# A change to a kernel

A Trainium2 kernel in raw Bass. Each change is traced through the code before it is run; then its result is given, and at the end why.

## The inputs

From the reference program:

~~~python
D_MODEL = 1024
BATCH = 1
SEQ = 512
DEPTH = 2
DA_HEADS = 8
DA_HEAD_DIM = 64
DA_WIDTH = DA_HEADS * 2 * DA_HEAD_DIM
SSD_WIDTH = D_MODEL
SSD_HEAD_DIM = 64
SSD_HEADS = SSD_WIDTH // SSD_HEAD_DIM
SSD_GROUPS = 2
SSD_STATE = 128
SSD_CONV = 4
SSD_CHUNK = 128
SSD_CONV_DIM = SSD_WIDTH + 2 * SSD_GROUPS * SSD_STATE
SW_HEADS = 16
SW_KV_HEADS = 2
SW_GQ = SW_HEADS // SW_KV_HEADS
SW_HEAD_DIM = 64
SW_WIDTH = SW_HEADS * SW_HEAD_DIM
SW_KV_WIDTH = SW_KV_HEADS * SW_HEAD_DIM
WINDOW = 128
Q_BLOCK = 128
EPS = 1e-5
N_EVEN = (DEPTH + 1) // 2
N_ODD = DEPTH // 2
EVEN_IN = 4 * DA_WIDTH + SSD_WIDTH + SSD_CONV_DIM + SSD_HEADS
EVEN_SPLITS = [DA_WIDTH, 2 * DA_WIDTH, 3 * DA_WIDTH, 4 * DA_WIDTH,
               4 * DA_WIDTH + SSD_WIDTH, 4 * DA_WIDTH + SSD_WIDTH + SSD_CONV_DIM]
ODD_IN = 2 * SW_WIDTH + 2 * SW_KV_WIDTH
ODD_SPLITS = [SW_WIDTH, SW_WIDTH + SW_KV_WIDTH, SW_WIDTH + 2 * SW_KV_WIDTH]
DEPTH_2 = 1
HEAD_DIM = 64
SB_HEADS = 4
DSA_HEADS = 4
NSA_HEADS = 4
def setup_inputs(seed=0):
    out = dict(first_inputs(seed))
    for name, value in second_inputs(seed + 1).items():
        if name != "x":
            out[name + "_2"] = value
    return out
def setup_inputs(seed=0):
    import zlib
    import numpy as np
    out = dict(_drawn_inputs(seed))
    spreads = {}
    factors = {'conv_b_a': 2.788,
     'ssd_norm_a': 3.955,
     'lambda_q1_a': 8.0,
     'lambda_k1_a': 8.0,
     'lambda_k2_a': 2.8,
     'subln_a': 6.812,
     'norm_c': 7.126,
     'b_in_c': 4.336,
     'cmp_pos_k_2': 8.0,
     'cmp_pos_v_2': 3.475,
     'norm_mem_q_2': 8.0,
     'norm_mem_kv_2': 6.816,
     'sinks_c': 4.913,
     'norm_ffn_2': 8.0}
    for name, (base, spread) in spreads.items():
        noise = np.random.default_rng([zlib.crc32(name.encode()), seed]).standard_normal(out[name].shape)
        drawn = base * np.exp(spread * noise) if base else spread * noise
        out[name] = __import__('jax').numpy.asarray(drawn.astype(out[name].dtype))
    for name, factor in factors.items():
        out[name] = (out[name] * factor).astype(out[name].dtype)
    return out
~~~

## The kernel

This version passes the check below. Parts that the changes do not touch are left out, as marked.

~~~python
import math
from contextlib import ExitStack
import concourse.bass as bass
import numpy as np
from concourse import mybir
F32 = mybir.dt.float32
F32R = mybir.dt.float32r
ALU = mybir.AluOpType
ACT = mybir.ActivationFunctionType
AXX = mybir.AxisListType.X
P = 128
D = 1024
S = 512
NT = S // P
# ... lines 15 to 23 left out
NFF = FF // P
N_CMP = 31
EPS_A = 1e-5
# ... lines 27 to 62 left out
def build(nc, w_dram, x_dram, mem_dram, const_dram, cols_dram, rows_dram, big_dram, out_dram):
    ctx = ExitStack()
    with ctx:
# ... lines 66 to 96 left out
        ps = ctx.enter_context(nc.psum_tensor("ps", [P, 8, 512], F32))
# ... lines 98 to 126 left out
        ss = small[:, 0:64]
        ms = small[:, 64:128]
# ... lines 129 to 140 left out
        def stream(sp, n_cut):
            end = min(cut_before[0] + n_cut + RAW, N_UNITS)
            for u in range(issued[0], end):
                if u >= RAW:
                    sp.wait_ge(lo_ready, u - RAW + 1)
                sp.dma_start(raw[:, u % RAW, :], w_dram[u]).then_inc(raw_loaded[u % RAW], 16)
            issued[0] = max(issued[0], end)
# ... lines 148 to 168 left out
                def _(sp):
                    for s in old_sems:
                        sp.sem_clear(s)
                    for p in parts:
                        p.sync(sp)
                    stream(sp, n_cut)
                    for p in parts:
                        p.store(sp)
                @block.tensor
                def _(pe):
                    for p in parts:
                        for _ in p.pe(pe) or ():
                            pass
                @block.scalar
                def _(act):
                    for p in parts:
                        for _ in p.act(act) or ():
                            pass
                @block.vector
                def _(dve):
                    for p in parts:
                        for _ in p.dve(dve) or ():
                            pass
                @block.gpsimd
                def _(pool):
                    for p in parts:
                        p.pool(pool)
            end_stage(n_cut)
        def end_stage(n_cut):
            cut_before[0] += n_cut
            first_unit[0] = cut_before[0] - 1
            for s in old_sems:
                nc.release_semaphore(s)
            old_sems.clear()
        class Part:
            cuts = 0
            def sync(self, sp):
                pass
            def store(self, sp):
                pass
            def pe(self, pe):
                pass
            def act(self, act):
                pass
            def dve(self, dve):
                pass
            def pool(self, pool):
                pass
# ... lines 217 to 220 left out
        tables_loaded = sem("tables_loaded")
# ... lines 222 to 224 left out
        class Setup(Part):
            def sync(self, sp):
                for t in range(NT):
                    sp.dma_start(x[:, t, :], x_dram[t * P:(t + 1) * P, :]).then_inc(x_tile[t], 16)
            def act(self, act):
                act.dma_start(consts[:, 0:P], const_dram[:, 0:P]).then_inc(const_loaded, 16)
                act.dma_start(cols[:, :], cols_dram).then_inc(small_loaded, 16)
                act.dma_start(rows[:, :], rows_dram.partition_broadcast(P)).then_inc(small_loaded, 16)
            def pe(self, pe):
                pe.wait_ge(const_loaded, 16)
            def dve(self, dve):
                dve.memset(neg_half, -0.5).then_inc(setup_chain, 1)
            def pool(self, pool):
                pool.wait_ge(setup_chain, 1)
        class Lambda(Part):
            def act(self, act):
                act.wait_ge(lam_dots, 2)
                act.activation(small[:, 334:336], small[:, 332:334], ACT.Exp).then_inc(lam_exps, 1)
                act.activation(small[:, 336:352], row("a_log"), ACT.Exp).then_inc(lam_exps, 1)
                act.wait_ge(tables_loaded, 16)
            def dve(self, dve):
# ... lines 246 to 256 left out
                   .then_inc(setup_chain, 1)
# ... lines 258 to 263 stand in the diff
                    sem(tag + n) for n in ("_squared", "_mean", "_rooted", "_scaled", "_turned", "_out_hi", "_out_lo"))
                self.src, self.nt, self.eps, self.gain, self.xs, self.ready = src, nt, eps, gain, xs, ready
                self.first, self.tables, self.after = first, tables, after
                self.n_tok = nt * P
                self.cuts = 0 if first is None else 1
                if after:
                    after.after = self
            def act(self, act):
                for t in range(self.nt):
                    if self.ready:
                        act.wait_ge(*self.ready(t))
                    act.activation(self.xs[:, t, :], self.src[:, t, :], ACT.Square, scale=D ** -0.5,
                                   accum_out=ss[:, t:t + 1])\
                       .then_inc(self.squared, 1)
                yield
                if self.tables:
                    act.dma_start(consts[:, P:], const_dram[:, P:]).then_inc(tables_loaded, 16)
# ... lines 281 to 287 left out
            def add_eps(self, dve, t):
                dve.wait_ge(self.squared, t + 1)
                dve.tensor_scalar(ms[:, t:t + 1], ss[:, t:t + 1], self.eps, None, ALU.add).then_inc(self.mean, 1)
# ... lines 291 to 294 left out
            def beside(self, dve, t, half):
# ... lines 296 to 317 left out
            def pool(self, pool):
                for t in range(self.nt):
                    pool.wait_ge(self.mean, t + 1)
                    pool.tensor_tensor(rs[:, t:t + 1], ms[:, t:t + 1], neg_half[:, 0:1], ALU.pow)\
                        .then_inc(self.rooted, 1)
# ... lines 323 to 331 left out
        class Projection(Part):
            def __init__(self, tag, stage, jobs, outs, nt=NT, banks=(0, 1, 2, 3, 4, 5, 6, 7), norm=None, low="dve", beside=None):
                self.done, self.out_act, self.out_dve = sem(tag + "_done"), sem(tag + "_out_act"), sem(tag + "_out_dve")
# ... lines 335 to 341 left out
                self.norm, self.low, self.beside = norm, low, beside
                self.widths, self.last_unit = [], []
                u = 0
                for job in jobs:
# ... lines 346 to 348 left out
                        self.last_unit.append(u - 1)
# ... lines 350 to 355 stand in the diff
                    who = self.outs[j][0]
                    n = sum(o[0] == who for o in self.outs[:j + 1])
                    pe.wait_ge(self.out_act if who == "act" else self.out_dve, n)
            def pe(self, pe):
                u, i, n_tok = self.u0, 0, self.nt * P
                for job in self.jobs:
                    if job[0] == "F":
                        self.emptied(pe, i)
                        w = unit(pe, u)
                        for k in range(KD):
                            if self.norm and i == 0:
                                pe.wait_ge(self.norm.out_lo, k + 1)
# ... lines 368 to 373 left out
                        z.then_inc(self.done, 1)
# ... lines 375 to 381 left out
                    for k in range(KD):
                        if k % bk == 0:
                            w = unit(pe, u)
                        for t in range(self.nt):
# ... lines 386 to 390 left out
                            if k == KD - 1:
                                z.then_inc(self.done, 1)
# ... lines 393 to 396 left out
            def act(self, act):
                for f in range(self.n + 1):
                    if f < self.n:
                        cut_high(act, self.u0 + f + 1)
                    for i, (who, what, dst, arg) in enumerate(self.outs):
                        if who != "act" or self.last_unit[i] != f - 1:
                            continue
                        act.wait_ge(self.done, i + 1)
# ... lines 405 to 442 left out
            def pool(self, pool):
                if self.low == "pool":
                    for f in range(1, self.n + 1):
                        cut_low(pool, self.u0 + f)
        class Combine(Part):
            def __init__(self, tag, stage, y, nk, x_back=0, before=None):
                self.done, self.out_dve = sem(tag + "_done"), sem(tag + "_out_dve")
                self.u0, self.y, self.nk, self.x_back, self.before = START[stage], y, nk, x_back, before
                self.cuts = nk - 1
                self.after = None
            def ready(self, t):
                return self.out_dve, 2 * t + 2
            def act(self, act):
                for k in range(1, self.nk):
                    cut_high(act, self.u0 + k)
# ... lines 458 to 493 left out
        class Turn(Part):
            def __init__(self, tag, src, dst, nk, gain=None, gate=None):
                self.turned, self.silued, self.gated, self.out_hi, self.out_lo = (
                    sem(tag + n) for n in ("_turned", "_silued", "_gated", "_out_hi", "_out_lo"))
                self.src, self.dst, self.nk, self.gate, self.silus_issued = src, dst, nk, gate, False
                self.gain = gain or (lambda k: 1.0)
            def pe(self, pe):
                for k in range(self.nk):
                    for t in range(NT):
                        last = pe.transpose(ps[:, k, t * P:(t + 1) * P], self.src(t, k), ident)
                    last.then_inc(self.turned, 1)
# ... lines 505 to 531 left out
            def pool(self, pool):
                for k in range(self.nk if self.gate else 0):
                    pool.wait_ge(self.out_hi, k + 1)
                    pool.tensor_tensor(self.dst(k)[1], self.gate(k), self.dst(k)[0].bitcast(F32),
                                       ALU.subtract).then_inc(self.out_lo, 1)
# ... lines 537 to 542 stand in the diff
            NS = 2
            NP = 4
            LAG = 3 if maps == 2 else 4
            NPT = LAG - 1
            fills = fill.n if fill else 0
            def first_turn(step):
                return min(step, n) * fill.pe_turns // n
# ... lines 550 to 559 left out
            scored, maxed, expd, mixed, turned, pT_out, valued, out_done, dve_chain, esunk, squared = (
                sem(tag + "_" + m) for m in names)
            def score(i, m):
                return ps[:, (i % NS) * maps + m, 0:units[i]["w"]]
            def prob(i, m):
                a = ((i % NP) * maps + m) * 512
                return scr[:, a:a + units[i]["w"]]
            def pT(i):
                a = (i % NPT) * 512
                return big_row[:, a:a + 512] if maps == 2 else scr[:, 2048 + a:2560 + a]
            def stat(first, i, m=None):
# ... lines 571 to 590 stand in the diff
                    for step in range(n + LAG):
                        if step < n:
                            i, u = step, units[step]
                            if i >= NS:
                                pe.wait_ge(expd if u["mask"] is None else maxed, i - NS + 1)
                            for m in range(maps):
# ... lines 597 to 600 left out
                        if 2 <= step < n + 2:
                            i, u = step - 2, units[step - 2]
                            pe.wait_ge(mixed if maps == 2 else expd, i + 1)
# ... lines 604 to 609 left out
                        if step >= LAG:
# ... lines 611 to 617 left out
                                                 u["v"][b], start=b == 0, stop=b == nb - 1)
# ... lines 619 to 626 stand in the diff
                    for step in range(n + (LAG + 2 if squares else 2)):
# ... lines 628 to 649 left out
                        if squares and step >= LAG + 2:
                            i, u = step - LAG - 2, units[step - LAG - 2]
                            act.wait_ge(out_done, i + 1)
                            if i:
                                act.wait_ge(squared, i)
                            act.activation(junk[:, :], u["out"], ACT.Square, accum_out=squares(i))\
# ... lines 656 to 663 stand in the diff
                    def beside_turns(step):
                        return (min(step + 1, n) * lead.turns // n - min(step, n) * lead.turns // n) if lead else 0
                    if lead:
                        next(beside)
# ... lines 668 to 716 left out
                    for _ in filler or ():
# ... lines 718 to 724 stand in the diff
            NP = min(4, (4096 - 2 * width) // (2 * width))
# ... lines 726 to 728 left out
            fills = fill.n if fill else 0
            def first_turn(step):
                return min(step, fill.span or n) * fill.pe_turns // (fill.span or n)
# ... lines 732 to 738 left out
                sem(tag + "_" + m) for m in names)
# ... lines 740 to 748 left out
            def stat(first, i, m=None):
# ... lines 750 to 769 stand in the diff
                    for step in range(n + LAG):
                        if step < n:
                            i, u = step, units[step]
                            if i >= NS:
                                pe.wait_ge(expd if u["mask"] is None else maxed, i - NS + 1)
# ... lines 775 to 809 left out
                        if joint:
                            for _ in range(pe_turns(step, 1)):
# ... lines 812 to 819 stand in the diff
                    for step in range(n + 2):
                        if rest and step in (3, 5):
                            rest.later_act(act, 11 + (step - 3) // 2)
                        for _ in range(turns(step)):
                            next(filler, None)
                        for g, heads_g in enumerate(groups):
# ... lines 826 to 838 left out
                            if step < n:
                                i, u = step, units[step]
                                act.wait_ge(maxed, i + 1)
                                for m in heads_g:
# ... lines 843 to 845 left out
                                    whole = u["mask"] is None
# ... lines 847 to 849 left out
                                if g == ng - 1:
# ... lines 851 to 858 stand in the diff
                    def beside_turns(step):
                        return lead.rounds(step + 1) - lead.rounds(step) if lead else 0
                    if lead:
                        next(beside)
# ... lines 863 to 866 left out
                    for step in range(n + LAG + 1):
# ... lines 868 to 904 left out
                        if fill and step == 0:
                            fill.prepare(dve)
                        for _ in range(turns(step)):
                            next(filler, None)
                        for _ in range(beside_turns(step)):
                            next(beside, None)
                    for _ in filler or ():
# ... lines 912 to 918 stand in the diff
        qT, kT, gT = part(Q, [8, S]), part(K, [8, S]), part(G, [8, S])
        v_tok, z_tok = part(V, [NT, D]), part(Z, [NT, D])
        xbc = part(XBC, [12, S])
        dt_T = small[:, 400:912]
        jobs = [("F",)] * 16 + [("T", 512, 2)] * 4 + [("F",)]
        outs = [("act" if j % 2 == 0 else "dve", "copy", qT[:, j, :], 0.125 * 2.0 ** (j + 1)) for j in range(8)]
        outs += [("act" if j % 2 == 0 else "dve", "copy", kT[:, j, :], 1.0) for j in range(8)]
        for tok, what in ((v_tok, "copy"), (z_tok, "silu")):
            for c in range(2):
                for t in range(NT):
                    who = "act" if what == "silu" or t % 2 == 0 else "dve"
# ... lines 930 to 936 stand in the diff
        fill_a = Projection("in_a2", "in_a2", [("F",)] * 12, outs, banks=(6, 7), low="pool")
        fill_g = Projection("in_a3", "in_a3", [("F",)] * 8, [("dve", "gate", gT[:, j, :], 1.0) for j in range(8)],
                            banks=(2, 3), low="pool")
        tanhed = sem("tanhed")
        units = []
        for h in range(DA_H):
            for t in range(NT):
                w = (t + 1) * P
                units.append(dict(q=[token(qT[m * 64:m * 64 + 64, h, :], t) for m in range(2)],
                                  k=[kT[m * 64:m * 64 + 64, h, 0:w] for m in range(2)], w=w,
# ... lines 947 to 953 stand in the diff
        sl_mean, sl_rooted, sl_scaled, silu_done = (
            sem(m) for m in ("sl_mean", "sl_rooted", "sl_scaled", "silu_done"))
# ... lines 956 to 958 left out
        class GateFill(Part):
            cuts = fill_g.n
# ... lines 961 to 965 left out
            def act_turn(self, act):
# ... lines 967 to 970 left out
                if j >= 0:
                    act.wait_ge(fill_g.done, j + 1)
                    act.activation(gate_a[:, j, :], fill_g.bank(j, S), ACT.Tanh, scale=0.5).then_inc(tanhed, 1)
            def dve_turn(self, dve, j):
                dve.wait_ge(tanhed, j + 1)
                dve.scalar_tensor_tensor(gate_a[:, j, :], gate_a[:, j, :], 1.0, fill_g.bank(j, S), ALU.add, ALU.mult)\
                   .then_inc(fill_g.out_dve, 1)
            started_pe, turns_act = False, 0
        gates = GateFill()
# ... lines 980 to 986 stand in the diff
            def act(self, act):
# ... lines 988 to 992 left out
                gates.act_turn(act)
                for j in range(12):
                    act.activation(xbc[:, j, :], xbc[:, j, :], ACT.Silu).then_inc(silu_done, 1)
            def pool(self, pool):
                pool.wait_ge(sl_mean, 1)
                for t in range(NT):
                    pool.tensor_tensor(rs[:, t * 8:t * 8 + 8], ms[:, t * 8:t * 8 + 8], neg_half[:, 0:8], ALU.pow)\
                        .then_inc(sl_rooted, 1)
                cut_low(pool, fill_g.u0 + 1)
            def scale(self, eng, t):
                eng.wait_ge(sl_rooted, t + 1)
                ya_t = heads_a[:, t * 8:t * 8 + 8, :]
                eng.tensor_tensor(ya_t, ya_t, rs[:, t * 8:t * 8 + 8].unsqueeze(2).broadcast_to([P, 8, P]),
                                  ALU.mult).then_inc(sl_scaled, 1)
            def dve(self, dve):
                v, nabs, relu = small[:, 720:784], small[:, 784:848], small[:, 848:912]
# ... lines 1009 to 1015 stand in the diff
                dve.tensor_scalar(relu, v, 0.0, None, ALU.max).then_inc(dt_chain, 1)
                for t in range(NT):
                    self.scale(dve, t)
                dve.wait_ge(dt_ln, 1)
                dve.wait_ge(dt_chain, 2)
# ... lines 1021 to 1035 left out
        def times_dt(eng, t, done):
            eng.tensor_tensor(xdt[:, t, :].rearrange("p (h d) -> p h d", h=SSD_H),
                              xs_tok[:, t, :].rearrange("p (h d) -> p h d", h=SSD_H),
                              dtv[:, t * 16:(t + 1) * 16].unsqueeze(2).broadcast_to([P, SSD_H, SSD_P]),
                              ALU.mult).then_inc(done, 1)
# ... lines 1041 to 1120 left out
            def pool(self, pool):
                cut_low(pool, fill_g.u0 + 2)
                pool.wait_ge(xs_out_act, 4)
                pool.wait_ge(xs_out_dve, 4)
                times_dt(pool, NT - 1, xdt_pool)
                cut_low(pool, fill_g.u0 + 3)
# ... lines 1127 to 1425 left out
            def pool(self, pool):
                for k in range(8):
                    if k == 4:
                        pool.wait_ge(gs_mean, 1)
                        pool.tensor_tensor(rs[:, 0:8], ms[:, 0:8], neg_half[:, 0:8], ALU.pow).then_inc(gs_rooted, 1)
                    pool.wait_ge(self.ya_hi_out, k + 1)
                    pool.tensor_tensor(h_lo[:, k, :], gate_a[:, k, :], h_hi[:, k, :].bitcast(F32),
                                       ALU.subtract).then_inc(self.ya_lo_out, 1)
        out_a = OutA()
        norm_c = Norm("norm_c", x, NT, EPS_A, "norm_c", part(12288, [NT, D]), out_a.ready,
# ... lines 1436 to 1445 left out
        jobs = [("F",)] * 10
        outs = [("dve", "bias", k_once, (col("bk"), 1.0)), ("dve", "bias", v_once, (col("bv"), 1.0))]
# ... lines 1448 to 1451 left out
        class Stacks:
# ... lines 1453 to 1455 left out
            def later_act(self, act, f):
                i = f - 2
                if i == 0 or 2 <= i < 10:
                    whole, _, hi = self.source(i)
                    act.wait_ge(in_c.out_dve, i + 1)
# ... lines 1461 to 1477 left out
            def later(self, dve, f):
                i = f - 2
                if i == 0 or 2 <= i < 10:
                    whole, lo, hi = self.source(i)
                    dve.wait_ge(c_hi, 2 if i == 0 else 2 * i)
                    for m, r in enumerate(HALVES):
                        dve.tensor_tensor(lo[r, :], whole[r, :], hi[r, m, :].bitcast(F32), ALU.subtract)\
                           .then_inc(c_lo, 1)
        stacks = Stacks()
        in_c = Projection("in_c", "in_c", jobs, outs, banks=(0, 1, 2, 3, 4, 5, 6), norm=norm_c, beside=stacks)
        class KeyCopies(Part):
            def act(self, act):
                act.wait_ge(values_turned, 1)
                act.activation(v_tok, ps[:, 7, :].rearrange("p (t d) -> p t d", t=NT), ACT.Copy)
            def pe(self, pe):
                pe.wait_ge(norm_c.out_lo, 8)
                pe.wait_ge(in_c.out_dve, 2)
                for t in range(NT):
# ... lines 1496 to 1503 stand in the diff
        units = []
        for h in range(0, SW_H, 2):
            kv = h // 8
            for t in range(NT):
                lo = max(t - 1, 0) * P
                w = (t + 1) * P - lo
                units.append(dict(q=[token(q_stack[:, h + m, :], t) for m in range(2)],
                                  halves=[half[:, kv, lo:lo + w] for half in (k_his, k_los)], w=w,
                                  ready=(queries_c, 32 * (h // 2 + 1)),
                                  mask=const("sw")[:, 2 * P - w:],
# ... lines 1514 to 1516 left out
# ... lines 1517 to 1523 stand in the diff
        out_c = Combine("out_c", "out_c", lambda k: (h_hi[:, k, :], h_lo[:, k, :]), 8, before=turn_c)
        class RowNorm(Part):
            def __init__(self, tag, eps, after, loads, store=False):
                self.squared, self.mean, self.rooted, self.scaled = (
                    sem(tag + m) for m in ("_squared", "_mean", "_rooted", "_scaled"))
                self.eps, self.storing, self.before, self.loads = eps, store, after, loads
                after.after = self
            def act(self, act):
                for t in range(NT):
                    act.wait_ge(*self.before.ready(t))
                    act.activation(scr[:, t * D:(t + 1) * D], x[:, t, :], ACT.Square, scale=D ** -0.5,
                                   accum_out=ss[:, 32 + t:33 + t])\
                       .then_inc(self.squared, 1)
            def pool(self, pool):
                for t in range(NT):
                    pool.wait_ge(self.mean, t + 1)
                    pool.tensor_tensor(rs[:, 32 + t:33 + t], ms[:, 32 + t:33 + t], neg_half[:, 0:1], ALU.pow)\
                        .then_inc(self.rooted, 1)
# ... lines 1542 to 1545 left out
            def add_eps(self, dve, t):
                dve.wait_ge(self.squared, t + 1)
                dve.tensor_scalar(ms[:, 32 + t:33 + t], ss[:, 32 + t:33 + t], self.eps, None, ALU.add)\
                   .then_inc(self.mean, 1)
            def beside(self, dve, t, half):
# ... lines 1551 to 1556 left out
            def dve(self, dve):
                self.add_eps(dve, NT - 1)
                self.scale(dve, NT - 1)
            def store(self, sp):
                if self.storing:
                    for t in range(NT):
                        sp.wait_ge(self.scaled, t + 1)
                        sp.dma_start(out_dram[t * P:(t + 1) * P, :], x[:, t, :]).then_inc(stored, 16)
                    sp.wait_ge(stored, 16 * NT)
        class TwoNorms(Norm):
            def __init__(self, tag, eps_x, eps, gain, xs, after, first):
                super().__init__(tag, x, NT, eps, gain, xs, after.ready, first=first, after=after)
                self.weighted, self.squared_x, self.eps_in, self.both, self.root_x, self.x_out = (
                    sem(tag + m) for m in ("_weighted", "_squared_x", "_eps_in", "_both", "_root_x", "_x_out"))
                self.eps_x = eps_x
# ... lines 1572 to 1590 left out
            def pool(self, pool):
                for t in range(NT):
                    pool.wait_ge(self.both, t + 1)
                    pool.tensor_tensor(rs[:, t:t + 1], ms[:, t:t + 1], neg_half[:, 0:1], ALU.pow)\
                        .then_inc(self.rooted, 1)
                pool.wait_ge(self.mean, 1)
                pool.tensor_tensor(rs[:, 32:36], ms[:, 32:36], neg_half[:, 0:4], ALU.pow).then_inc(self.root_x, 1)
# ... lines 1598 to 1650 left out
        class Mixer(Part):
# ... lines 1652 to 1739 left out
            def dve(self, dve):
                for f in range(self.n + 1):
# ... lines 1742 to 1744 left out
                    if 0 <= j < N_ROPE:
                        dve.wait_ge(self.done, j + 1)
# ... lines 1747 to 1754 left out
                    elif 0 <= j < N_FT and j % 2 == 0:
                        dve.wait_ge(self.done, j + 1)
# ... lines 1757 to 1761 left out
                for t in range(NT):
                    dve.wait_ge(self.done, N_FT + t + 1)
# ... lines 1764 to 1775 left out
        fill_m2 = Projection("in_m2", "in_m2", [("F",)] * 10,
# ... lines 1777 to 1785 left out
        sb_masks, sb_sum_of, sb_hi = (sem(m) for m in ("sb_masks", "sb_sum_of", "sb_hi"))
# ... lines 1787 to 1801 stand in the diff
                        next(filler)
# ... lines 1803 to 1836 left out
                for h in range(4):
# ... lines 1838 to 1840 left out
                    fill_unit()
# ... lines 1842 to 1849 stand in the diff
                        act.wait_ge(sb_z, 4 * h + 4)
# ... lines 1851 to 1873 left out
                for h in range(4):
# ... lines 1875 to 1878 left out
                    if h < 3:
                        exponential(h + 1)
                        logarithm(h + 1)
# ... lines 1882 to 1889 stand in the diff
                        dve.wait_ge(sb_sum, 4 * (h - 1))
# ... lines 1891 to 1909 left out
                for h in range(4):
# ... lines 1911 to 1915 left out
                    if h < 3:
# ... lines 1917 to 1923 stand in the diff
        ix_scored, ix_relu, ix_sum, ix_top, ix_sel, gate_m2 = (
            sem(m) for m in ("ix_scored", "ix_relu", "ix_sum", "ix_top", "ix_sel", "gate_m2"))
        fill_m3 = Projection("in_m3", "in_m3", [("F",)] * 14,
                             [("act", "tanh", gm[:, 10 + j, :], 0.5) for j in range(14)], banks=(6, 7), low="pool")
# ... lines 1928 to 1953 left out
        class Selection:
# ... lines 1955 to 1959 left out
            def sync(self, sp):
                sp.dma_start(mem_x, mem_dram.rearrange("(t p) d -> p t d", p=P)).then_inc(mem_loaded, 16)
                sp.dma_start(big_row[:, :], big_dram[1, :].partition_broadcast(P)).then_inc(big_loaded, 16)
            def pool(self, pool, fill):
                for f in range(1, fill.n + 1):
                    cut_low(pool, fill.u0 + f)
                    if f == 7:
                        make_blocks(pool)
# ... lines 1968 to 2026 left out
        units = []
# ... lines 2028 to 2094 left out
        class GatesThenBlocks(Part):
            n = cuts = fill_m3.n + Compression.n
            u0, blocks, rest = fill_m3.u0, Compression(), 12
# ... lines 2098 to 2100 left out
            def pe(self, pe):
                yield from fill_m3.pe(pe)
                for _ in range(self.rest):
                    yield
                yield from self.blocks.pe(pe)
            def act(self, act):
                gate_turns = fill_m3.act(act)
                for _ in range(fill_m3.n):
                    next(gate_turns)
                    yield
                for _ in gate_turns:
                    pass
                yield from self.blocks.act(act)
            def dve(self, dve):
                for _ in range(fill_m3.n):
                    yield
                yield from self.blocks.dve(dve)
        for t in range(NT):
            w = (t + 1) * P
            for h in (0, 2):
                units.append(dict(q=[token(ft[r, h // 2, :], t) for r in HALVES], k=[ft[r, 6, 0:w] for r in HALVES],
                                  w=w, mask=selected(t) if t else const("causal")[:, S - w:S], slope=[1.0, 1.0],
                                  v=[[tv[:, b, 256:320]] * 2 for b in range(t + 1)],
# ... lines 2124 to 2130 stand in the diff
            sem(m) for m in cs_names)
# ... lines 2132 to 2142 left out
        fill_kv = Projection(
            "mem_kv", "mem_kv", [("F",)] * 2 + [("T", 256, 4)],
# ... lines 2145 to 2156 stand in the diff
                        next(filler)
# ... lines 2158 to 2173 left out
                for t in range(NT):
                    last = pe.matmul(ps[:, 2 + t // 2, t % 2 * 256:(t % 2 + 1) * 256],
                                     cs_turned_p[:, t * P:(t + 1) * P], vc_diag, start=True, stop=True)
                    if t % 2:
# ... lines 2178 to 2185 stand in the diff
                act.activation(cs_flat, cs_flat, ACT.Exp).then_inc(cs_exp, 1)
                next(filler)
                for _ in norm:
                    pass
                act.wait_ge(cs_turned, 1)
# ... lines 2191 to 2201 stand in the diff
                    ins.then_inc(cs_chain, 1)
# ... lines 2203 to 2210 left out
                norm = norm_kv.dve(dve)
# ... lines 2212 to 2223 left out
                filler = fill_kv.dve(dve)
                next(filler)
                next(filler)
                for i in range(2):
                    dve.wait_ge(cs_valued, i + 1)
                    dve.tensor_tensor(o_abc[:, 2 * i:2 * i + 2, 512:768], ps[:, 2 + i, :].rearrange("p (t d) -> p t d", t=2),
# ... lines 2230 to 2236 stand in the diff
                      lambda k: (o_parts[0][:, k, :], o_parts[1][:, k, :]), 6)
# ... lines 2238 to 2241 left out
        class Up(Part):
            cuts, nk = 6, 8
# ... lines 2244 to 2318 left out
        fill_q = Projection("mem_q2", "mem_q2", [("F",)], [("dve", "copy", mem_q[:, 1, :], 0.125)], banks=(6, 7))
        fill_q.span, fill_q.starts = 3, (0, KD - 1)
        units = []
        for h in (0, 2):
            for t in range(NT):
                units.append(dict(q=[token(mem_q[r, h // 2, :], t) for r in HALVES],
                                  k=[mem_kT[r, h // 2, :] for r in HALVES], w=2 * P, mask=None,
                                  v=[[mem_v[:, b, (h + m) * 64:(h + m + 1) * 64] for m in range(2)] for b in range(2)],
# ... lines 2327 to 2333 stand in the diff
                          before=turn_m)
# ... lines 2335 to 2339 left out
        class FeedForward(Part):
            done, silu, prod, hi, lo = (sem(m) for m in ("ff_done", "ff_silu", "ff_prod", "ff_hi", "ff_lo"))
            cuts = 2 * NFF
            u0 = START["ffn_in"]
            def pe(self, pe):
                for i in range(2 * NFF):
# ... lines 2346 to 2355 left out
                    z.then_inc(self.done, 1)
            def act(self, act):
                for j in range(NFF + 1):
                    if j < NFF:
                        cut_high(act, self.u0 + 2 * j + 1)
                        act.wait_ge(self.done, 2 * j + 1)
# ... lines 2362 to 2368 left out
            def dve(self, dve):
                for j in range(NFF + 1):
                    if j < NFF:
                        cut_low(dve, self.u0 + 2 * j + 1)
                        cut_low(dve, self.u0 + 2 * j + 2)
                        dve.wait_ge(self.done, 2 * j + 2)
# ... lines 2375 to 2424 left out
    stream = []
# ... lines 2426 to 2490 left out
        [tiles(a["norm_a"][0]), tiles(a["norm_c"][0]), tiles(a["norm_mix_2"][0]), tiles(a["norm_mem_q_2"][0]),
         tiles(a["norm_mem_kv_2"][0]), tiles(a["norm_ffn_2"][0]), tiles(a["ssd_norm_a"][0]), tiles(a["subln_a"][0]),
         conv_w, tiles(a["conv_b_a"][0]), tiles(bc[0:1024]),
         tiles(bc[1024:1280]), pos,
         tiles(bc[1280:2304]), a["cmp_w2_k_2"][0], a["cmp_w2_k_2"][0], a["cmp_w2_v_2"][0]], 1))
# ... lines 2496 to 2509 left out
~~~

## The check

Each version is built for the chip and then run in the instruction-level simulator with its race detector on. The run must end, and the outputs must be finite and agree with the reference within bounds. A version can fail by a data race, a semaphore race, a deadlock, NaN or inf, wrong values, a read of memory that it has not written, or a refusal by the build. The simulator fills memory that was never written with NaN and refuses most reads of bytes that still belong to an earlier tile. The race detector takes semaphore waits and drains, with what follows from them, as order. Queue order serves between TensorE's matmuls and transposes, except in the row-tile case below; on another engine it does not order a compute instruction's write after an earlier compute instruction's read, whatever the distance. It also counts as data races, when nothing orders them, two engines on one PSUM bank and 32-partition quadrant, reads included; two matmuls from different row tiles of one tiling mode into one bank and quadrant; and two Pool instructions in which different Q7 cores both read or both write the same 16 partitions, the cores being counted from each operand's start partition. A wait on an engine's compute instruction covers its earlier compute instructions. Most reads of SBUF or PSUM bytes last written under another tensor's name are refused, padding included.

## Change 1, to the kernel above

~~~diff
--- before.py
+++ after.py
@@ -258,6 +258,9 @@
                 dve.wait_ge(setup_chain, 4)
                 dve.tensor_scalar(neg_lam, small[:, 352:353], LAMBDA_INIT, -1.0, ALU.add, ALU.mult)\
                    .then_inc(sub_ready, 1)
+                dve.wait_ge(tables_loaded, 16)
+            def pe(self, pe):
+                pe.wait_ge(tables_loaded, 16)
         class Norm(Part):
             def __init__(self, tag, src, nt, eps, gain, xs, ready=None, first=None, tables=False, after=None):
                 (self.squared, self.mean, self.rooted, self.scaled, self.turned, self.out_hi, self.out_lo) = (
@@ -350,6 +353,11 @@
                 assert u == self.n and len(self.widths) == len(outs), (tag, u, self.n)
             def bank(self, i, n):
                 return ps[:, self.banks[i % len(self.banks)], 0:n]
+            def all_read(self, pe):
+                for who, done in (("act", self.out_act), ("dve", self.out_dve)):
+                    n = sum(o[0] == who for o in self.outs)
+                    if n:
+                        pe.wait_ge(done, n)
             def emptied(self, pe, i):
                 j = i - len(self.banks)
                 if j >= 0:
@@ -537,6 +545,11 @@
             def wait_bank(self, pe, b):
                 if b < self.nk:
                     pe.wait_ge(self.gated if self.gate else self.out_lo, b + 1)
+        class Emptied(Part):
+            def __init__(self, projection):
+                self.projection = projection
+            def pe(self, pe):
+                self.projection.all_read(pe)
         def attend(tag, units, maps=1, fill=None, squares=None, lead=None):
             n = len(units)
             t_bank, nb_t, o_bank, nb_o = (2, 2, 4, 2) if maps == 1 else (4, 1, 5, 1)
@@ -571,20 +584,17 @@
                 a = first + (2 * (i % 4) if maps == 2 else i % 8)
                 return small[:, a:a + maps] if m is None else small[:, a + m:a + m + 1]
             NMAX, DEN, RDEN, ESINK, RATIO = 300, 308, 316, 324, 354
-            with nc.Block() as block:
-                @block.sync
-                def _(sp):
+            class Attention(Part):
+                cuts = fills
+                def sync(self, sp):
                     if lead:
                         lead.sync(sp)
-                    stream(sp, fills)
-                @block.gpsimd
-                def _(pool):
+                def pool(self, pool):
                     if lead:
                         lead.pool(pool, fill)
                     elif fill:
                         fill.pool(pool)
-                @block.tensor
-                def _(pe):
+                def pe(self, pe):
                     filler = fill.pe(pe) if fill else None
                     if lead:
                         lead.pe(pe, filler)
@@ -619,8 +629,7 @@
                             last.then_inc(valued, 1)
                     for _ in filler or ():
                         pass
-                @block.scalar
-                def _(act):
+                def act(self, act):
                     filler = fill.act(act) if fill else None
                     if lead:
                         lead.act(act, filler)
@@ -656,8 +665,7 @@
                                .then_inc(squared, 1)
                     for _ in filler or ():
                         pass
-                @block.vector
-                def _(dve):
+                def dve(self, dve):
                     links = [0]
                     filler = fill.dve(dve) if fill else None
                     beside = lead.dve(dve, filler) if lead else None
@@ -718,7 +726,7 @@
                         pass
                     for _ in beside or ():
                         pass
-            end_stage(fills)
+            return Attention()
         def attend_pairs(tag, units, width, fill=None, lead=None, rest=None):
             n = len(units)
             NS, LAG = 2, 3
@@ -750,20 +758,17 @@
                 a = first + 2 * (i % 4)
                 return small[:, a:a + 2] if m is None else small[:, a + m:a + m + 1]
             NMAX, DEN, RDEN, ESINK = 300, 308, 316, 324
-            with nc.Block() as block:
-                @block.sync
-                def _(sp):
+            class Pairs(Part):
+                cuts = fills
+                def sync(self, sp):
                     if lead:
                         lead.sync(sp)
-                    stream(sp, fills)
-                @block.gpsimd
-                def _(pool):
+                def pool(self, pool):
                     if lead:
                         lead.pool(pool, fill)
                     elif fill:
                         fill.pool(pool)
-                @block.tensor
-                def _(pe):
+                def pe(self, pe):
                     filler = fill.pe(pe) if fill else None
                     if lead:
                         lead.pe(pe, filler)
@@ -812,8 +817,7 @@
                                 next(filler, None)
                     for _ in filler or ():
                         pass
-                @block.scalar
-                def _(act):
+                def act(self, act):
                     filler = fill.act(act) if fill else None
                     if lead:
                         lead.act(act, filler)
@@ -851,8 +855,7 @@
                                     last.then_inc(expd, 1)
                     for _ in filler or ():
                         pass
-                @block.vector
-                def _(dve):
+                def dve(self, dve):
                     links = [0]
                     filler = fill.dve(dve) if fill else None
                     beside = lead.dve(dve, filler) if lead else None
@@ -912,7 +915,7 @@
                         pass
                     for _ in beside or ():
                         pass
-            end_stage(fills)
+            return Pairs()
         def token(ap, t):
             return ap[:, t * P:(t + 1) * P]
         Q, K, V, G, Z, XBC = 0, 4096, 8192, 12288, 16384, 20480
@@ -930,7 +933,7 @@
                     outs.append((who, what, tok[:, t, c * 512:(c + 1) * 512], 1.0))
         outs += [("dve", "copy", dt_T[:, :], 1.0)]
         norm_a = Norm("norm_a", x, NT, EPS_A, "norm_a", part(G, [NT, D]), lambda t: (x_tile[t], 16), first=0, tables=True)
-        run(Setup(), norm_a, Projection("in_a", "in_a", jobs, outs, norm=norm_a), Lambda())
+        first_projection = Projection("in_a", "in_a", jobs, outs, norm=norm_a)
         y_a = x
         conv_chain = sem("conv_chain")
         outs = [("dve", "conv", xbc[:, j, :], (4 * j, j, conv_chain)) for j in range(12)]
@@ -947,7 +950,7 @@
                                   mask=const("alibi")[:, S - w:S], slope=2.0 ** -(h + 1),
                                   v=[v_tok[:, b, h * P:(h + 1) * P] for b in range(t + 1)], dv=P,
                                   out=y_a[:, t, h * P:(h + 1) * P]))
-        attend("da", units, maps=2, fill=fill_a, squares=lambda i: ss[:, i % NT * 8 + i // NT:i % NT * 8 + i // NT + 1])
+        first_attention = attend("da", units, maps=2, fill=fill_a, squares=lambda i: ss[:, i % NT * 8 + i // NT:i % NT * 8 + i // NT + 1])
         dta = small[:, 400:464]
         dtv = small[:, 464:528]
         decays = small[:, 528:720]
@@ -980,7 +983,7 @@
         class DtAndScale(Part):
             def pe(self, pe):
                 for t in range(NT):
-                    last = pe.transpose(ps[:, 7, t * 16:(t + 1) * 16], dt_T[0:16, t * P:(t + 1) * P],
+                    last = pe.transpose(ps[:, 0, t * 16:(t + 1) * 16], dt_T[0:16, t * P:(t + 1) * P],
                                         ident[0:16, 0:16])
                 last.then_inc(dt_turned, 1)
                 gates.pe_turns(pe, 8)
@@ -1009,7 +1012,7 @@
                 dve.tensor_scalar(ms[:, 0:32], ss[:, 0:32], 1.0 / P, EPS_A, ALU.mult, ALU.add).then_inc(sl_mean, 1)
                 dve.wait_ge(dt_turned, 1)
                 dve.tensor_tensor(v.rearrange("p (t h) -> p t h", t=NT),
-                                  ps[:, 7, 0:64].rearrange("p (t h) -> p t h", t=NT),
+                                  ps[:, 0, 0:64].rearrange("p (t h) -> p t h", t=NT),
                                   row("dt_bias").unsqueeze(1).broadcast_to([P, NT, 16]), ALU.add).then_inc(dt_chain, 1)
                 dve.wait_ge(dt_chain, 1)
                 dve.scalar_tensor_tensor(nabs, v, -1.0, v, ALU.mult, ALU.min).then_inc(dt_biased, 1)
@@ -1496,8 +1499,6 @@
                     last = pe.transpose(ps[:, 7, t * P:(t + 1) * P], v_once[:, t * P:(t + 1) * P], ident)
                 last.then_inc(values_turned, 1)
                 pe.wait_ge(keys_c, 96)
-        run(gates, DtAndScale(), TokenMajor(), Chunks(), out_a, norm_c,
-            in_c, KeyCopies())
         fill_c = Projection("in_c2", "in_c2", [("F",)] * 8,
                             [("dve", "bias", gT[:, j, :], (col("bg", j), 1.0)) for j in range(8)],
                             banks=(6, 7), low="pool")
@@ -1517,7 +1518,9 @@
                                   sink=[row("sinks")[:, h + m:h + m + 1] for m in range(2)],
                                   neg_sink=[neg_sink[:, h + m:h + m + 1] for m in range(2)]))
         fill_c.span = len(units) + 2
-        attend_pairs("sw", units, 2 * P, fill=fill_c, rest=stacks)
+        run(Setup(), norm_a, first_projection, Lambda(), Emptied(first_projection), first_attention, gates, DtAndScale(), TokenMajor(), Chunks(), out_a, norm_c,
+            in_c, KeyCopies(),
+            attend_pairs("sw", units, 2 * P, fill=fill_c, rest=stacks))
         recycle()
         turn_c = Turn("oc", lambda t, k: o_tok[:, t, k * P:(k + 1) * P], lambda k: (h_hi[:, k, :], h_lo[:, k, :]), 8,
                       gate=lambda k: gT[:, k, :])
@@ -1787,15 +1790,11 @@
         def spl(half, h, b, first):
             a = tri_at[b] + first * P - b * P
             return half[:, h % 2, a:tri_at[b] + S - b * P]
-        with nc.Block() as block:
-            @block.sync
-            def _(sp):
-                stream(sp, fill_m2.n)
-            @block.gpsimd
-            def _(pool):
+        class StickBreaking(Part):
+            cuts = fill_m2.n
+            def pool(self, pool):
                 fill_m2.pool(pool)
-            @block.tensor
-            def _(pe):
+            def pe(self, pe):
                 filler = fill_m2.pe(pe)
                 def fill_unit():
                     for _ in range(KD):
@@ -1842,8 +1841,7 @@
                     values(h)
                     if h < 3:
                         fill_unit()
-            @block.scalar
-            def _(act):
+            def act(self, act):
                 filler = fill_m2.act(act)
                 def magnitude(h):
                     for b in range(NT):
@@ -1882,8 +1880,7 @@
                         next(filler)
                 for _ in filler:
                     pass
-            @block.vector
-            def _(dve):
+            def dve(self, dve):
                 filler = fill_m2.dve(dve)
                 def softplus(h):
                     if h >= 2:
@@ -1917,7 +1914,7 @@
                         softplus(h + 1)
                 for _ in filler:
                     pass
-        end_stage(fill_m2.n)
+        run(StickBreaking())
         sel = arena[:, 25088:26624]
         sel_at = (None, 0, 256, 640)
         relu_at = ((), (0, 256, 512, 768), (1024, 1408, 1792, 2176), (2560, 3072, 3584, 0))
@@ -2124,7 +2121,7 @@
                                   out=o_abc[:, t, 256 + h * 64:256 + (h + 2) * 64]))
                 if t:
                     units[-1]["mask_ready"] = (ix_sel, t)
-        attend_pairs("swa", units, S, fill=GatesThenBlocks(), lead=Selection())
+        run(attend_pairs("swa", units, S, fill=GatesThenBlocks(), lead=Selection()))
         cs_names = ["cs_scored", "cs_chain", "cs_shifted", "cs_exp", "cs_prob", "cs_turned", "cs_pT", "cs_valued",
                     "cs_out"]
         cs_scored, cs_chain, cs_shifted, cs_exp, cs_prob, cs_turned, cs_pT, cs_valued, cs_out = (
@@ -2145,12 +2142,9 @@
             [("act", "copy", mem_kT[:, 0, :], 1.0), ("dve", "copy", mem_kT[:, 1, :], 1.0),
              ("act", "copy", mem_v[:, 0, :], 1.0), ("dve", "copy", mem_v[:, 1, :], 1.0)], nt=2, banks=(0, 1, 5, 6),
             norm=norm_kv)
-        with nc.Block() as block:
-            @block.sync
-            def _(sp):
-                stream(sp, fill_kv.n)
-            @block.tensor
-            def _(pe):
+        class CompressedKeys(Part):
+            cuts = fill_kv.n
+            def pe(self, pe):
                 filler = fill_kv.pe(pe)
                 def fill_unit():
                     for _ in range(KD):
@@ -2178,8 +2172,7 @@
                         last.then_inc(cs_valued, 1)
                 for _ in filler:
                     pass
-            @block.scalar
-            def _(act):
+            def act(self, act):
                 norm, filler = norm_kv.act(act), fill_kv.act(act)
                 next(norm)
                 act.wait_ge(cs_shifted, 1)
@@ -2191,11 +2184,9 @@
                 act.activation(cs_turned_p, ps[:, 4, :], ACT.Copy).then_inc(cs_pT, 1)
                 for _ in filler:
                     pass
-            @block.gpsimd
-            def _(pool):
+            def pool(self, pool):
                 norm_kv.pool(pool)
-            @block.vector
-            def _(dve):
+            def dve(self, dve):
                 links = [0]
                 def link(ins):
                     links[0] += 1
@@ -2230,7 +2221,7 @@
                                       o_abc[:, 2 * i:2 * i + 2, 512:768], ALU.add).then_inc(cs_out, 1)
                 for _ in filler:
                     pass
-        end_stage(fill_kv.n)
+        run(CompressedKeys())
         o_parts = halves("o_abc", ARENA, ARENA + 3072, 6)
         recycle()
         turn_o = Turn("om", lambda t, k: o_abc[:, t, k * P:(k + 1) * P],
@@ -2327,7 +2318,7 @@
                                   out=o_mem[:, t, h * 64:(h + 2) * 64]))
                 if h:
                     units[-1]["ready"] = (fill_q.out_dve, 1)
-        attend_pairs("mem", units, 2 * P, fill=fill_q)
+        run(attend_pairs("mem", units, 2 * P, fill=fill_q))
         turn_m = Turn("omem", lambda t, k: o_mem[:, t, k * P:(k + 1) * P],
                       lambda k: (om_parts[0][:, k, :], om_parts[1][:, k, :]), 2)
         mem_out = Combine("mem_out", "mem_out", lambda k: (om_parts[0][:, k, :], om_parts[1][:, k, :]), 2,
~~~

### Trace

1. The diff, in order.
- Lambda: `dve` and `pe` each gain `wait_ge(tables_loaded, 16)`.
- Projection: new `all_read`, in which PE waits on the full counts of `out_act` and `out_dve`.
- New Part `Emptied`, which calls `all_read` on PE.
- `attend` and `attend_pairs`: the bodies move from an own `nc.Block()` plus `end_stage` into Parts with `cuts = fills`.
- `first_projection` and `first_attention` are named, not run at once.
- DtAndScale: the dt transposes and their dve read move from PSUM bank 7 to bank 0, columns 0:64.
- The run of `gates ... KeyCopies()` is removed. One run now holds Setup, norm_a, in_a, Lambda, Emptied, the da attention, gates, DtAndScale, TokenMajor, Chunks, out_a, norm_c, in_c, KeyCopies and the sw attention.
- StickBreaking, swa, CompressedKeys and mem: the same blocks, as Parts each run alone.

2. The last group first. `run(StickBreaking())`, `run(attend_pairs("swa", ...))`, `run(CompressedKeys())` and `run(attend_pairs("mem", ...))` each still open one block. `run` emits `stream(sp, n_cut)` after the parts' `sync`, which is where `lead.sync(sp)` stood before, and ends with `end_stage(n_cut)`. `cuts` equals the former argument (`fill_m2.n`, `fills`, `fill_kv.n`). Two block ends are lost, both in the first run: in_a/Lambda to da, and da to gates. A third is lost between KeyCopies and sw.

3. Boundary in_a to da, PSUM. da scores use banks `(i % NS) * maps + m`: unit 0 in banks 0 and 1, unit 1 in banks 2 and 3. Could dve or act still be reading an in_a result there? `Emptied.pe` waits for all act outs and all dve outs before the first score. q, k, v and dt_T are written by those same outs, so they are complete too. That closes both the bank question and the operand question.

4. Same boundary, SBUF. da writes its output into `y_a = x`, while norm_a's act Square reads x. PE's wait on `out_act` covers act's earlier Squares, and dve writes x only after PE's `valued`. The ss columns: norm_a wrote ss[:, 0:4] on act and `add_eps` read them on dve. da's act writes ss[:, 0] first, at i=0, after `act.wait_ge(out_done, 1)`, which is dve's and covers dve's earlier reads. The alibi mask is read by dve after `tables_loaded`. These close.

5. Same boundary, weight cutting. in_a cuts low parts on dve; fill_a has `low="pool"`. Could both engines increment `lo_ready` unordered, against SP's `wait_ge(lo_ready, u - RAW + 1)`? Act reaches fill_a's `cut_high` only after Lambda's `act.wait_ge(lam_dots, 2)`. Lambda's dve runs after in_a's dve, so if those dots are dve's, this wait covers all its low cuts. Pool's low cut subtracts the high part, which act makes later. The body of `cut_low` and the lines that increment `lam_dots` are left out; the printed lines show no break here.

6. Boundary da to gates, PSUM. da has 8 heads by 4 tiles = 32 units if `DA_H` is 8. Unit 30 is in banks 0 and 1, unit 31 in banks 2 and 3. dt goes to bank 0. PE waits `mixed` for i = 31 at step 33, after both maps' exponentials are needed by dve. Hence the reads of banks 0 to 3 are done before PE ends the attention. The move away from bank 7 avoids the last fill_a result (job 11, bank 7), which dve may still read. fill_g in banks 2 and 3 is covered by the same wait. Whether TokenMajor reuses bank 0 before dve's dt read is in left-out lines.

7. Same boundary, the statistics ss[:, 0:32]. Writers: act in da, at step i + LAG + 2, with LAG = 3:
`act.wait_ge(out_done, i + 1)`, then `act.activation(junk[:, :], u["out"], ACT.Square, accum_out=squares(i))` with `.then_inc(squared, 1)`.
squares(i) is ss column i%4*8 + i//4: i=0 gives 0, i=13 gives 8+3=11, i=31 gives 24+7=31. Act's loop has n + 5 = 37 steps, so the last is step 36, i=31.
Reader: DtAndScale.dve, whose first instruction is
`dve.tensor_scalar(ms[:, 0:32], ss[:, 0:32], 1.0 / P, EPS_A, ALU.mult, ALU.add).then_inc(sl_mean, 1)`.
It stands directly after the assignment of `v, nabs, relu`, with no wait between.

8. Is there some path from `squared` = 32 to dve? After its loop da's dve only drains `filler` and `beside`. The filler is fill_a's conv output, which waits on `done` from PE. PE waits on `mixed`, `pT_out` and outputs, and nothing printed there waits for `squared`. The only printed wait on it is act's own `act.wait_ge(squared, i)`. GateFill shows `act_turn` and `dve_turn`, driven from other parts. The direction is also adverse: square 31 itself waits for dve's `out_done` 32, so it starts after dve's last attention output, just when dve heads for the statistics. Formerly the block's end ordered the two. Lines 668 to 716 of dve's loop are left out, but nothing in that loop consumes ss. The suspicion stands: act's write of ss column 31 and dve's read of ss[:, 0:32] are unordered.

9. Does the scheduling hide it? The detector counts only waits and drains as order between engines, so timing does not matter. If dve really reads early, a head's scale could be wrong, but the unordered pair is reported on any timing.

10. Next, `scale` on dve: `ya_t` in x is multiplied in place after `sl_rooted`, which depends on pool and on dve's `sl_mean`. Act's Square reads `u["out"]`, in x. For i = 31 that is tile 3, head 7. Here too nothing brings act's completion to dve or pool, so the same missing wait leaves a write after read unordered.

11. Boundary KeyCopies to sw. v_tok is written by act without an increment, but PE reads it only after later act exponentials, which cover it. Bank 7 holds the turned values; fill_c's job 1 takes it some steps later, behind those exponentials. in_c has 10 jobs on 7 banks: jobs 7, 8, 9 sit in banks 0, 1, 2. KeyCopies' PE waits `in_c.out_dve` 2 and `keys_c` 96, and `emptied` for job 9 needs only out_dve 3. No `Emptied(in_c)` is given. Unit 0 is ready at `queries_c` 32. If the sw scores start in bank 0 (that line is left out), dve's read of job 7 is not ordered with them. This is a second possible conflict of the same class.

12. Weighing. No printed line points to a deadlock: each added wait is on an increment made earlier in program order of another engine, and `tables_loaded` is issued by act in norm_a. The statistics read of step 7 is met first and does not depend on the schedule; the bank conflict of step 11 comes later. The forecast is a data race on ss between ScalarE's last square sum and VectorE's `tensor_scalar`, lost with the removed block end.

Verdict before the run: it fails with a data race (chance of passing: 6 in 100).

### Result

The version failed with a data race.

~~~text
RaceCondition: Single-core race (core 0)
READ(small_62) without proper synchronization with prior op WRITE(small_62) which is Activation instruction #209, but this READ is only synchronized with Activation instructions through #208.
Prior Instruction I-4364 : ACT Activation wait:S[da_squared]>=28 out=[dt.float32@junk_49_set:[[128, 128], [1, 128]], dt.float32@small_62_set+7:[[936, 128], [1, 1]]] in=[dt.float32@x_56_set+896:[[4096, 128], [1, 128]], 0, 1, 0] func=ActivationFunctionType.Square  update:S[da_squared]++1
Current Instruction I-5685 : DVE TensorScalarPtr out=[dt.float32@small_62_set+64:[[936, 128], [1, 32]]] in=[dt.float32@small_62_set:[[936, 128], [1, 32]], 0.0078125, 0.00001] op0=AluOpType.mult reverse0=False op1=AluOpType.add reverse1=False apply_transpose=False is_tensor_scalar_addr=False is_scalar_tensor_tensor=False is_tensor_tensor_scan=False negate_second_output=False  update:S[sl_mean]++1
~~~

## Trying a fix

Step 7 found it: ScalarE's `da_squared` wait 28 marks unit 28, ss column 7; VectorE's `small_62` read reaches Activation #208, not #209. Removing the block end exposed it. VectorE needs `squared` at `n` before leaving attention. Step 11's unguarded PSUM boundary needs `Emptied(in_c)` likewise.

~~~diff
--- before.py
+++ after.py
@@ -727,4 +727,6 @@
                     for _ in beside or ():
                         pass
+                    if squares:
+                        dve.wait_ge(squared, n)
             return Attention()
         def attend_pairs(tag, units, width, fill=None, lead=None, rest=None):
@@ -1520,5 +1522,5 @@
         fill_c.span = len(units) + 2
         run(Setup(), norm_a, first_projection, Lambda(), Emptied(first_projection), first_attention, gates, DtAndScale(), TokenMajor(), Chunks(), out_a, norm_c,
-            in_c, KeyCopies(),
+            in_c, KeyCopies(), Emptied(in_c),
             attend_pairs("sw", units, 2 * P, fill=fill_c, rest=stacks))
         recycle()
~~~

The wait counts all 32 squares, ordering both the statistics read and the in-place scaling behind ScalarE. `Emptied(in_c)` orders VectorE's ten bank reads before sw scores. Neither should deadlock: the old block ends required the same work to finish first. No semaphore or storage is added. The main risk is another dependency in left-out lines, formerly covered by a removed block end, especially an SBUF overlay at the sw boundary. Chance of passing: 66 in 100.

The patched version passed the check.

The pass confirms that the wait for all 32 squares orders the statistics read; it cures the reported race, though nothing was run on a chip. VectorE's dt work, which follows the statistics read in program order, now also waits for the last square. "Step 11's unguarded PSUM boundary needs" and "VectorE's ten bank reads" rest on left-out lines; no run tested that hunk alone, so its need is unproven.

## Why change 1 failed

Before the change, the end of da's own `nc.Block()` stood between the square sums and the statistics. The rule comes from the stated check: only waits and drains order two engines. The Trainium skill's page "Trainium Architecture — The Big Picture" calls unsynchronised access to the same memory by independent engines a real hazard. On a chip, head 7, to which squares 28 to 31 belong, could therefore be normalised with stale sums (not run).

The trace in hindsight. Steps 7 and 8 decided it: no wait carries `squared` to dve before the read of `ss[:, 0:32]`. They follow square 31, while the message names square 28, the first beyond what dve had covered.

Step 2 is false in "Two block ends are lost". Four blocks become one, so three are lost, as its own last sentence adds.

Step 5 rested on the left-out `cut_low` and `lam_dots` lines, and step 8 on lines 668 to 716. Step 10's overwrite of x was not reported; the new wait covers it. Step 11's conflict was not reported either, and its score bank is unprinted. The patched version guards that boundary with `Emptied(in_c)`, but no run had the `squared` wait without it.

To carry over. When separate blocks are merged into one, list each engine's trailing instructions in the earlier block, here the accumulator writes that lag the main loop, and find for each a wait that orders behind it the next engine to read or overwrite the bytes it writes, to overwrite the bytes it reads, or to use its PSUM bank and quadrant. A wait on a later compute instruction of the same engine serves as well.
